# A change to a kernel

A Trainium2 kernel in raw Bass. Each change is traced through the code before it is run; then its result is given, and at the end why.

## The inputs

From the reference program:

~~~python
D_MODEL = 2048
BATCH = 1
SEQ = 256
DEPTH = 2
N_A_LAYERS = DEPTH // 2
N_B_LAYERS = DEPTH - N_A_LAYERS
RWKV_HEAD = 64
RWKV_HEADS = D_MODEL // RWKV_HEAD
D_DECAY_LORA = max(32, int(round(1.8 * D_MODEL ** 0.5 / 32)) * 32)
D_AAA_LORA = max(32, int(round(1.8 * D_MODEL ** 0.5 / 32)) * 32)
D_GATE_LORA = max(32, int(round(0.6 * D_MODEL ** 0.8 / 32)) * 32)
GN_EPS = 64e-5
MOBA_HEAD_DIM = 128
MOBA_HEADS = D_MODEL // MOBA_HEAD_DIM
MOBA_BLOCK = 256
MOBA_TOPK = 3
MOBA_Q_CHUNK = 32
NEG = -1e30
D_FF = ((8 * D_MODEL // 3 + 255) // 256) * 256
ALPHA = (2 * DEPTH) ** 0.25
BETA = (8 * DEPTH) ** -0.25
LN_EPS = 1e-5
kernel_name = "yoco_rwkv7_moba_deepnorm"
_drawn_inputs = setup_inputs
def setup_inputs(seed: int = 0) -> dict:
    key = jax.random.key(seed)
    ks = iter(jax.random.split(key, 40))
    f32 = jnp.float32
    D, F, H, N = D_MODEL, D_FF, RWKV_HEADS, RWKV_HEAD
    A, Bn = N_A_LAYERS, N_B_LAYERS
    HD = MOBA_HEADS * MOBA_HEAD_DIM
    def dense(shape, fan_in, scale=1.0):
        return jax.random.normal(next(ks), shape, f32) * (scale * fan_in ** -0.5)
    def noise(shape, s):
        return jax.random.normal(next(ks), shape, f32) * s
    ratio = jnp.arange(D, dtype=f32) / (D - 1)
    w0_base = -6.0 + 5.0 * ratio ** 0.85 + 0.5
    return {
        "x": jax.random.normal(next(ks), (BATCH, SEQ, D), f32),
        "a_mix": jax.random.uniform(next(ks), (A, 6, D), f32, 0.1, 0.9),
        "a_w_r": dense((A, D, D), D),
        "a_w_k": dense((A, D, D), D),
        "a_w_v": dense((A, D, D), D),
        "a_w_o": dense((A, D, D), D, BETA),
        "a_w0": w0_base[None, :] + noise((A, D), 0.1),
        "a_w1": dense((A, D, D_DECAY_LORA), D, 0.1),
        "a_w2": dense((A, D_DECAY_LORA, D), D_DECAY_LORA, 0.1),
        "a_a0": noise((A, D), 0.1),
        "a_a1": dense((A, D, D_AAA_LORA), D, 0.1),
        "a_a2": dense((A, D_AAA_LORA, D), D_AAA_LORA, 0.1),
        "a_g1": dense((A, D, D_GATE_LORA), D),
        "a_g2": dense((A, D_GATE_LORA, D), D_GATE_LORA),
        "a_k_k": 0.85 + noise((A, D), 0.02),
        "a_k_a": 1.0 + noise((A, D), 0.02),
        "a_r_k": -0.04 + noise((A, H, N), 0.02),
        "a_lnx_w": 1.0 + noise((A, D), 0.02),
        "a_lnx_b": noise((A, D), 0.02),
        "kv_w_k": dense((D, HD), D),
        "kv_w_v": dense((D, HD), D),
        "b_w_q": dense((Bn, D, HD), D),
        "b_w_o": dense((Bn, HD, D), HD, BETA),
        "ffn_w_gate": dense((DEPTH, D, F), D),
        "ffn_w_up": dense((DEPTH, D, F), D),
        "ffn_w_down": dense((DEPTH, F, D), F, BETA),
        "ln1_w": 1.0 + noise((DEPTH, D), 0.02),
        "ln1_b": noise((DEPTH, D), 0.02),
        "ln2_w": 1.0 + noise((DEPTH, D), 0.02),
        "ln2_b": noise((DEPTH, D), 0.02),
    }
def setup_inputs(seed=0):
    import zlib
    import numpy as np
    out = dict(_drawn_inputs(seed))
    spreads = {}
    factors = {'a_w1': 8.0,
     'a_w2': 8.0,
     'a_a0': 5.771,
     'a_a1': 8.0,
     'a_a2': 8.0,
     'a_k_k': 8.0,
     'a_k_a': 8.0,
     'a_r_k': 7.811,
     'a_lnx_w': 8.0,
     'a_lnx_b': 8.0}
    for name, (base, spread) in spreads.items():
        noise = np.random.default_rng([zlib.crc32(name.encode()), seed]).standard_normal(out[name].shape)
        drawn = base * np.exp(spread * noise) if base else spread * noise
        out[name] = __import__('jax').numpy.asarray(drawn.astype(out[name].dtype))
    for name, factor in factors.items():
        out[name] = (out[name] * factor).astype(out[name].dtype)
    return out
~~~

## The kernel

This version passes the check below. Parts that the changes do not touch are left out, as marked.

~~~python
from contextlib import ExitStack
import numpy as np
import concourse.bass as bass
from concourse import mybir
F32 = mybir.dt.float32
F32R = mybir.dt.float32r
ALU = mybir.AluOpType
ACT = mybir.ActivationFunctionType
AX = mybir.AxisListType
P = 128
D = 2048
T = 256
TT = T // P
# ... lines 14 to 30 left out
CHUNK = 64
PAIRS = D // P
GROUPS = PAIRS // 2
# ... lines 34 to 54 left out
LEVELS = 6
HEADS = 16
DEPTH = 2
ALPHA = float((2 * DEPTH) ** 0.25)
LN_EPS = 1e-5
# ... lines 60 to 63 left out
C_ID, C_TI, C_IND, C_I64, C_LM, C_AR, C_CAP = np.cumsum(
    [0, P, P, 2, CHUNK, LEVELS * CHUNK, 2 * CHUNK]).tolist()
C_END = C_CAP + 3 * P
def constants():
    i = np.arange(P)
    s, t = i[:, None], i[None, :]
    same = s // CHUNK == t // CHUNK
# ... lines 71 to 73 left out
    c[:, C_IND:C_IND + 2] = np.where(s // CHUNK == np.arange(2)[None, :], -DECAY, 0)
    s, t = i[:, None] % CHUNK, np.arange(CHUNK)[None, :]
    c[:, C_I64:C_I64 + CHUNK] = s == t
    for l in range(LEVELS):
        m = 2 ** l
        a, b = (s, t) if l else (t, s)
        c[:, C_LM + l * CHUNK:C_LM + (l + 1) * CHUNK] = (s == t) | ((a // (2 * m) == b // (2 * m)) & (a // m % 2 == 1) & (b // m % 2 == 0))
    c[:, C_AR:C_AR + CHUNK] = s < t
    c[:, C_AR + CHUNK:C_AR + 2 * CHUNK] = s <= t
# ... lines 83 to 98 left out
class Count:
    def __init__(self, sem):
        self.sem, self.base, self.n = sem, 0, 0
    def up(self, ins):
        ins.then_inc(self.sem, 1)
# ... lines 104 to 113 left out
def trunk(nc, x, rows, rwkv_rows, lora, w, consts, ln_rows, y):
    with ExitStack() as ctx:
        def sem(name):
            return ctx.enter_context(nc.semaphore(name))
        def sb(name, shape, dt=F32, stack=ctx):
            return stack.enter_context(nc.sbuf_tensor(name, shape, dt))
# ... lines 120 to 131 left out
        with ExitStack() as early:
            rec2 = sb("rec2", [P, 8192], stack=early)
# ... lines 134 to 150 left out
        ps = ctx.enter_context(nc.psum_tensor("ps", [P, 8, NB], F32))
# ... lines 152 to 171 left out
        LK = big[:, 16 * KB:96 * KB].rearrange("p (n x) -> p n x", n=2)
        rowsn = carve(big, 121 * KB, P)
        rowsl = carve(big, 122 * KB, P)
        xn = K_
        w1 = carve(big, 56 * KB, KT, LR)
        a1 = carve(big, 62 * KB, KT, LR)
        g1 = carve(big, 40 * KB, KT, LG)
        w2 = carve(big, 0, D)
        a2 = carve(big, 8 * KB, D)
        places = {"a2t": [a2t, 0, 28 * KB], "rec2": [rec2, 0, 8192]}
        def tmp(place, *shape):
            n = int(np.prod(shape))
            p = places[place]
            p[1] += n
            assert p[1] <= p[2], place
            return carve(p[0], p[1] - n, *shape)
        masks = carve(big, 121 * KB, C_CAP - C_TI)
        def mask(at, *shape):
            return carve(masks, at - C_TI, *shape)
        tri_i, ind, eye64 = mask(C_TI, P), mask(C_IND, 2), mask(C_I64, CHUNK)
        mask_lv, mask_ar = mask(C_LM, LEVELS, CHUNK), mask(C_AR, 2 * CHUNK)
# ... lines 193 to 199 stand in the diff
        S = tmp("a2t", 2, 3, CHUNK)
        PC = carve(pad_ring, 0, 3, 2, 4)
        y_sq = carve(big, 32 * KB, TT, 2 * P)
        parb, parw = carve(a2t, 28 * KB, 2, 2 * P), carve(a2t, 30 * KB, 2, 2 * P)
        g2p = [tmp("rec2", 2, 2 * P) for _ in range(3)]
        E = carve(big, 36 * KB, 2, TT, 2 * P)
        BH = (A_, K_)
        rk = carve(big, 32 * KB, NB)
        ntmp = carve(big, 36 * KB, TT, NB)
        zf = carve(big, 104 * KB + KB // 2, WHOLE * KC, T)
        rawf = raw[:].rearrange("p s k n -> p s (k n)").rearrange("p s (k n) -> p s k n", k=FK)
        H = carve(common, 0, TT, D)
        Zn = carve(common, 16 * KB, TT, D)
        hF = carve(a2t, KT * T, KT, T)
        gtmp = carve(common, 32 * KB, TT, NB)
        wb = carve(big, 40 * KB, 2, D)
        wb_last = carve(a2t, 0, 2, D)
        land = carve(big, 88 * KB, PLAIN, KC, NB)
        spare = alo.rearrange("p (s k m) t -> p s k (m t)", s=RING, k=KC)
        done = carve(held, 0, TT, D)
        done_k = [done[:, t, 0:KC * NB].rearrange("p (k n) -> p k n", k=KC) for t in range(TT)]
        held_hi = [spare[:, 0], spare[:, 2], done_k[0], carve(held, 32 * KB, KC, NB)]
        held_lo = [spare[:, 1], spare[:, 3], done_k[1], done[:, :, KC * NB:KC * NB + NB]]
        Kn = carve(big, 40 * KB, TT, D)
        Vn = carve(big, 56 * KB, TT, D)
        Qn = carve(big, 72 * KB, TT, D)
        okept = carve(big, 88 * KB, KEPT, 2, T)
        QKT = [carve(big, (100 + 4 * n) * KB, 2, 4 * P) for n in range(2)]
        Sm = [carve(big, (108 + 3 * n) * KB, 2, 3 * P) for n in range(2)]
        PT = [carve(big, (114 + 3 * n) * KB, 2, 3 * P) for n in range(2)]
        cap = carve(big, 120 * KB, 3 * P)
        raw_landed = [sem(f"raw_landed{s}") for s in range(RING)]
        hi_done, split_done, chunk_used = sem("hi_done"), sem("split_done"), sem("chunk_used")
        bank_free = [sem("bank_free0"), sem("bank_free1")]
        x_in = [sem(f"x_in{b}") for b in range(NJ)]
        rows_in, g1_in, wa2_in, id_in = (sem(n) for n in ("rows_in", "g1_in", "wa2_in", "id_in"))
        wa1_in = [sem("w1_in"), sem("a1_in")]
        xt_made, xt_copied, xx_done, rows_made = (
            sem(n) for n in ("xt_made", "xt_copied", "xx_done", "rows_made"))
        lmix_done, lora1_made, lora1_copied, ones_set, lora2_made, lora2_copied = (
            sem(n) for n in ("lmix_done", "lora1_made", "lora1_copied", "ones_set", "lora2_made", "lora2_copied"))
        mix_done, mixhi_done, act_ready = sem("mix_done"), sem("mixhi_done"), sem("act_ready")
# ... lines 242 to 252 stand in the diff
        g2_in = [sem(f"g2_in{s}") for s in range(3)]
        bonus_set, last_z = sem("bonus_set"), sem("last_z")
# ... lines 255 to 261 stand in the diff
        zt_kept, zhi_done, w_used = sem("zt_kept"), sem("zhi_done"), sem("w_used")
        tile_done = sem("tile_done")
        xhat_done, ln_tr, ln_aff, ln_hi, h_done = (sem(n) for n in ("xhat_done", "ln_tr", "ln_aff", "ln_hi", "h_done"))
        h_tr, hhi_done, hlo_done = (sem(n) for n in ("h_tr", "hhi_done", "hlo_done"))
        qk_tr, qkt_set, s_made, nm_set, p_set, p_normed, pt_made, pt_set, o_made, o_kept, ohi_set, olo_set, s_read = (
            sem(n) for n in ("qk_tr", "qkt_set", "s_made", "nm_set", "p_set", "p_normed", "pt_made", "pt_set", "o_made", "o_kept", "ohi_set", "olo_set", "s_read"))
        y_out = sem("y_out")
        block = ctx.enter_context(nc.Block())
        @block.sync
        def _(sp):
            def chunk(c, s, src):
                if not isinstance(c, int) or c >= RING:
                    sp.wait_ge(split_done, c - (RING - 1))
                sp.dma_start(raw[:, s], src.rearrange("(k p) n -> p k n", p=P)).then_inc(raw_landed[s], 16)
            def stream(c0, mats, kt, col):
                for n, m in enumerate(mats):
                    for j in range(kt // KC):
                        c = n * (kt // KC) + j
                        chunk(c0 + c, c % RING, m[j * KC * P:(j + 1) * KC * P, col])
            def stream_first(c0, m, done):
                for ch in range(CJ):
                    rows = m[ch * KC * P:(ch + 1) * KC * P, 0:NB]
# ... lines 284 to 371 left out
        def _(pool):
# ... lines 373 to 385 left out
            pool.wait_ge(xt_made, KT // KC)
# ... lines 387 to 409 left out
            def then(k, ins):
                pstep.up(ins)
# ... lines 412 to 422 left out
            def across(v):
                return v.unsqueeze(1).broadcast_to([P, TT, 2 * P])
            def bonus(g):
# ... lines 426 to 428 left out
                pool.wait_ge(lq[0]["uhw_made"], g + 1)
                wait_aside(1, lq[1]["uhw_made"], g + 1)
                pool.wait_ge(parb_in[g % 2], 16 * (g // 2 + 1))
                then(2, nc.gpsimd.tensor_tensor(heads(KN_), heads(V_), bsum[:, :, g * 4:(g + 1) * 4].unsqueeze(3).broadcast_to([P, TT, 4, HD]), ALU.mult))
# ... lines 433 to 464 left out
            pool.wait_ge(lq[0]["post_made"], GROUPS)
            wait_aside(6, lq[1]["post_made"], GROUPS)
# ... lines 467 to 478 left out
        def half(n):
            return slice(n * CHUNK, (n + 1) * CHUNK)
        @block.tensor
        def _(pe):
            mm, tr = nc.tensor.matmul, nc.tensor.transpose
            def chunk(c, ch, parity, kt, hi, lo):
                s = (ch + (CF * parity if kt == FT else 0)) % RING
                pe.wait_ge(split_done, c + (ch + 1))
                for k2 in range(KC):
                    k = ch * KC + k2
                    for t in range(TT):
                        o, tok = ps[:, 2 * parity + t, :], slice(t * P, (t + 1) * P)
                        mm(o, hi[:, k, tok], whi[:, s, k2, :], start=(k == 0), stop=False)
                        mm(o, hi[:, k, tok], wlo[:, s, k2, :], start=False, stop=False)
                        last = mm(o, lo[:, k, tok], whi[:, s, k2, :], start=False, stop=(k == kt - 1))
# ... lines 494 to 498 left out
            def last_job(c, u, kt, hi, lo):
# ... lines 500 to 504 left out
                for t in range(TT):
                    tok = slice(t * P, (t + 1) * P)
                    for ch in range(per - kept, per):
# ... lines 508 to 511 left out
                        for k2 in range(KC):
                            k = ch * KC + k2
                            mm(ps[:, 2 + t, :], hi[:, k, tok], wh[:, k2, :], start=False, stop=False)
                            mm(ps[:, 2 + t, :], hi[:, k, tok], wl[:, k2, :], start=False, stop=False)
                            last = mm(ps[:, 2 + t, :], lo[:, k, tok], wh[:, k2, :], start=False, stop=(k == kt - 1))
# ... lines 517 to 537 left out
            for g in range(KT // KC):
# ... lines 539 to 545 left out
                last.then_inc(xt_made, 1)
            pe.wait_ge(xt_copied, KT // KC)
            for n, (m, buf) in enumerate(((w1, L_), (a1, A_))):
                pe.wait_ge(wa1_in[n], 16)
                mx = buf.rearrange("p t (k n) -> p (t k) n", n=T)
                for k in range(KT):
                    if k % KC == 0:
                        pe.wait_ge(lmix_done, n * KT + k + KC)
                    last = mm(ps[0:LR, 4 + n, 0:T], m[:, k, :], mx[:, k, :], start=(k == 0), stop=(k == KT - 1))
# ... lines 555 to 557 left out
            for k in range(KT):
                pe.wait_ge(lmix_done, 2 * KT + k + 1)
                for m in range(2):
                    last = mm(ps[:, 6 + m, 0:T], g1[:, k, m * P:(m + 1) * P], mx[:, k, :], start=(k == 0), stop=(k == KT - 1))
# ... lines 562 to 564 left out
            for n in range(2 * NJ):
# ... lines 566 to 570 left out
                for t in range(TT):
                    last = mm(ps[:, 4 + 2 * (n % 2) + t, :], h[0:LR + 1, t * P:(t + 1) * P],
# ... lines 573 to 579 left out
            def decays(g):
                cs = slice(g * 2 * P, (g + 1) * 2 * P)
                if g:
                    for q in lq:
                        pe.wait_ge(q["g_set"], g)
                mm(ps[:, 4], tri_i, L_[:, :, cs], start=True, stop=True)
                for a in range(2):
                    for t in range(TT):
                        last = mm(ps[:, 6, 4 * a + 2 * t:4 * a + 2 * t + 2], L_[:, t, (2 * g + a) * P:(2 * g + a + 1) * P], ind, start=True, stop=True)
                last.then_inc(cum_made, 1)
            def transposes_of(g):
                for a, q in enumerate(lq):
                    if a == 0:
                        pe.wait_ge(nat_done, g + 1)
                    if g > 1:
                        pe.wait_ge(q["y_set"], g - 1)
# ... lines 596 to 605 left out
            def products(g, a):
                q = lq[a]
                pe.wait_ge(q["arT_set"], g + 1)
                pe.wait_ge(q["bkT_set"], g + 1)
                for x in range(2):
                    for t in range(TT):
                        for u in range(2):
                            for h in range(2):
                                last = mm(ps[half(u), 4 + 2 * a + h, (x * TT + t) * P:(x * TT + t + 1) * P], BK[half(h), a, x, t, half(u)],
                                          RI[g % 2][half(h), a, 2 * u + t, 0:2], start=True, stop=True)
                last.then_inc(q["g_made"], 1)
            def crossed(place, made):
                for j in range(4):
                    for a in (1, 0):
                        for u in range(2):
                            last = place(j, j // TT, j % TT, a, half(u), half(u if a else 1 - u))
                        if j == 3:
                            last.then_inc(lq[a][made], 1)
            def values(g):
                if g >= EARLY:
                    pe.wait_ge(fill_copied, g - EARLY + 1)
                for q in lq:
# ... lines 628 to 657 stand in the diff
            def chunks_of(g, a):
                q = lq[a]
                pe.wait_ge(q["uhw_set"], g + 1)
                if g + 2 < GROUPS:
                    pe.wait_ge(cum_read, g + 3)
                bank, own = (A_of(a), B_of(a)), G[g % 2]
                for t, u in ((1, 0), (0, 1)):
                    for h in range(2):
                        mm(bank[u][half(h), 2 * P:2 * P + CHUNK], UHW[half(u), a, h * TT + t, 1], own[half(u), a, 0, t, 1, h],
                           start=True, stop=False, skip_group_check=True)
                    for h in range(2):
                        mm(bank[u][half(h), 2 * P + CHUNK:3 * P], UHW[half(u), a, h * TT + t, 1], A_[half(u), t, columns(g, a, h)],
                           start=False, stop=False, skip_group_check=True)
                def entering(x, t, u, h):
                    to = P if t == 0 else P + CHUNK
                    rhs = V_[half(u), t, columns(g, a, h)] if x else UHW[half(u), a, h * TT + t, 0]
                    mm(bank[u][half(h), to:to + CHUNK], BH[x][half(u), t, columns(g, a, h)], rhs, start=False, stop=False, skip_group_check=True)
                for x in (1, 0):
                    for u in range(2):
                        for h in range(2):
                            entering(x, 0, u, h)
                    for h in range(2):
                        entering(x, 1, 0, h)
                        if x:
                            mm(bank[1][half(h), 3 * P:3 * P + CHUNK], UHW[half(1), a, h * TT + 1, 1], own[half(1), a, 0, 1, 1, h],
                               start=False, stop=False, skip_group_check=True)
                local(g, a, 0).then_inc(q["post_made"], 1)
            def local(g, a, cross):
                own = G[g % 2]
                for t in range(TT):
                    for x in (1, 0):
                        for u in range(2):
                            h = u ^ cross
                            rhs = V_[half(u), t, columns(g, a, h)] if x else UHW[half(u), a, h * TT + t, 0]
                            last = mm(ps[half(u), 4 + 2 * a + h, half(t)], own[half(u), a, x, t, 1, h], rhs,
                                      start=False, stop=False, skip_group_check=True)
                return last
            def state(g, c, aside=None):
                def entering(a, c):
                    t, u = c // 2, c % 2
                    for h in range(2):
                        last = mm(ps[half(u), 4 + 2 * a + h, half(t)], MQ[half(h), a, (1, 0, 2)[c - 1], half(0)], S[half(h), a, c - 1],
                                  start=False, stop=False, skip_group_check=True)
                    return last
                for a in (1, 0):
                    q = lq[a]
                    pe.wait_ge(q["s_set"], 3 * g + c)
                    if c == 3:
                        entering(a, 1)
                        entering(a, 3).then_inc(q["y_made"], 1)
# ... lines 708 to 712 left out
                    at = P if c == 1 else P + CHUNK
                    for h in range(2):
                        last = mm(ps[half(h), 4 + 2 * a + c % 2, at:at + CHUNK], MQ[half(h), a, 2 - c, half(1)], S[half(h), a, c - 1],
                                  start=False, stop=False, skip_group_check=True)
                    last.then_inc(q["s_made"], 1)
                    if a and aside:
                        aside()
            turn = [0, 0]
            def fill(n):
                for _ in range(n):
# ... lines 723 to 727 left out
                    if kind == "gate":
# ... lines 729 to 731 left out
                        last = mm(ps[:, 3, t * T:(t + 1) * T], hg[:, k, t * P:(t + 1) * P], g2p[g % 3][:, k],
# ... lines 733 to 735 left out
                    else:
# ... lines 737 to 741 left out
                        last = mm(ps[:, 3, t * T:(t + 1) * T], xxT[:, k, t * P:(t + 1) * P], rawf[:, s, k % FK],
# ... lines 743 to 757 left out
            def out_parts(n):
                for _ in range(n):
# ... lines 760 to 763 left out
                    last = mm(ps[:, t, :], zf[:, KC * g + k2, t * P:(t + 1) * P], raw[:, g, k2, :], start=(g == 0 and k2 == 0), stop=False)
# ... lines 765 to 767 left out
            def slot(s):
                more, old = s + 1 < GROUPS, s > 0
# ... lines 770 to 772 left out
                if not more:
# ... lines 774 to 776 left out
                if more:
# ... lines 778 to 800 left out
                if more:
                    transposes_of(s + 1)
                between("inner4")
                if not more:
                    for q in lq:
                        pe.wait_ge(q["y_set"], s)
# ... lines 807 to 809 left out
                if more:
# ... lines 811 to 815 left out
                if more:
# ... lines 817 to 821 left out
                if more:
# ... lines 823 to 864 left out
            for q in lq:
                pe.wait_ge(q["y_set"], GROUPS)
# ... lines 867 to 869 left out
            def z_chunk(e):
# ... lines 871 to 875 left out
                for k2 in range(KC):
                    k = ch * KC + k2
                    for t in range(TT):
                        o, tok, s = ps[:, 2 * b + t, :], slice(t * P, (t + 1) * P), e % RING
                        mm(o, ahi[:, k, tok], whi[:, s, k2, :], start=(b == 1 and k == 0), stop=False)
                        mm(o, ahi[:, k, tok], wlo[:, s, k2, :], start=False, stop=False)
                        last = mm(o, alo[:, k, tok], whi[:, s, k2, :], start=False, stop=(k == KT - 1))
# ... lines 883 to 888 left out
            def normed_job(n, name):
# ... lines 890 to 898 left out
                def plain(t, ch):
# ... lines 900 to 902 left out
                    for k2 in range(KC):
                        k = ch * KC + k2
                        last = mm(ps[:, t, :], hF[:, k, tok], raw[:, ch, k2, :], start=(k == 0), stop=False)
# ... lines 906 to 961 left out
            def scores(i):
# ... lines 963 to 966 left out
                for h in range(2):
                    mm(ps[:, 6 + h, 0:P], qkt[:, h, 0:P], qkt[:, h, 2 * P:3 * P], start=True, stop=True)
                    last = mm(ps[:, 6 + h, P:3 * P], qkt[:, h, P:2 * P], qkt[:, h, 2 * P:4 * P], start=True, stop=True)
                last.then_inc(s_made, 1)
# ... lines 971 to 978 left out
            def heads_out(i):
# ... lines 980 to 985 left out
                for h in range(2):
                    hs = slice((2 * i + h) * P, (2 * i + h + 1) * P)
                    mm(ps[:, 6 + h, 0:T], Vn[:, 0, hs], pt[:, h, 0:2 * P], start=True, stop=False, skip_group_check=True)
                    last = mm(ps[:, 6 + h, P:T], Vn[:, 1, hs], pt[:, h, 2 * P:3 * P], start=False, stop=True, skip_group_check=True)
                last.then_inc(o_made, 1)
            def out_chunk(e):
# ... lines 992 to 996 left out
                for k2 in range(KC):
                    k = ch * KC + k2
                    for t in range(TT):
                        o, tok, s = ps[:, 2 * b + t, :], slice(t * P, (t + 1) * P), e % RING
                        mm(o, ahi[:, k, tok], whi[:, s, k2, :], start=(k == 0), stop=False)
                        mm(o, ahi[:, k, tok], wlo[:, s, k2, :], start=False, stop=False)
                        last = mm(o, alo[:, k, tok], whi[:, s, k2, :], start=False, stop=(k == KT - 1))
# ... lines 1004 to 1040 left out
        def _(act):
            A = nc.scalar.activation
            def split_hi(c, u, n):
                for ch in range(n):
# ... lines 1045 to 1052 left out
                    nc.scalar.copy(whi[:, s], src).then_inc(hi_done, 1)
            act.wait_ge(rows_made, 2)
            nc.scalar.copy(mixT[:], ps[:, 0, 0:6 * KT]).then_inc(bank_free[0], 1)
            nc.scalar.copy(lnT[:], ps[:, 2, 0:P]).then_inc(bank_free[1], 1)
            for g in range(KT // KC):
                act.wait_ge(xt_made, g + 1)
                nc.scalar.copy(xT[:, g * KC:(g + 1) * KC, 1:T + 1], ps[:, 4 + g % 4, :].rearrange("p (k t) -> p k t", k=KC)).then_inc(xt_copied, 1)
            split_hi(0, 0, RING)
            def operand_hi(n, g):
                act.wait_ge(mix_done, n * (KT // KC) + g + 1)
                nc.scalar.copy(ahi[:, g * KC:(g + 1) * KC], xxT[:, g * KC:(g + 1) * KC] if n == 2 else mtmp[:, g % 2]).then_inc(mixhi_done, 1)
# ... lines 1064 to 1066 left out
            nc.scalar.copy(ha[0:LR], ps[0:LR, 5, 0:T]).then_inc(lora1_copied, 1)
# ... lines 1068 to 1079 left out
            def project(c0, n, dst, col=0):
                with act.Fori(0, n // 2) as i:
                    for b in range(2):
                        split_hi(i * (2 * CJ) + (c0 + b * CJ + RING), i * (2 * CJ // RING) + (c0 + b * CJ + RING) // RING, CJ)
                        act.wait_ge(chunk_used, i * (2 * CJ) + (c0 + (b + 1) * CJ))
                        nc.scalar.copy(dst[:, :, bass.ds(i * (2 * NB) + (col + b * NB), NB)], ps[:, 2 * b:2 * b + 2, :]).then_inc(bank_free[b], 1)
# ... lines 1086 to 1097 left out
            def evacuate(c0, b, dst):
                act.wait_ge(chunk_used, c0 + (b + 1) * CJ)
                nc.scalar.copy(dst[:, :, b * NB:(b + 1) * NB], ps[:, 2 * (b % 2):2 * (b % 2) + 2, :]).then_inc(bank_free[b % 2], 1)
# ... lines 1101 to 1122 left out
                    evacuate(n * NJ * CJ, NJ - 1, dst)
            project_first(0, K_, {1: 0, 2: 1})
            project_first(1, R_, {0: 2, 1: 3})
            project_first(2, V_, {})
            act.wait_ge(bank_free[0], 6)
            act.wait_ge(bank_free[1], 6)
            def turned(g, a):
                q = lq[a]
                act.wait_ge(q["tr_made"], g + 1)
                nc.scalar.copy(RI[g % 2][:, a, :, 0:2].rearrange("p j n c -> p n j c"),
                               ps[:, 4 + 2 * a].rearrange("p (n j c) -> p n j c", n=2, j=4)).then_inc(q["arT_set"], 1)
                if g:
                    act.wait_ge(q["g_made"], g)
                nc.scalar.copy(BK[:, a], ps[:, 5 + 2 * a].rearrange("p (n t c) -> p n t c", n=2, t=TT)).then_inc(q["bkT_set"], 1)
            def move(dst, src):
                nc.scalar.copy(dst[half(1)], src[half(0)])
                return nc.scalar.copy(dst[half(0)], src[half(1)])
            def value_part(g, a):
                q = lq[a]
                act.wait_ge(q["av_made"], g + 1)
                dst = L_[:, :, (2 * g + a) * P:(2 * g + a + 1) * P].rearrange("p t (h c) -> p h t c", h=2)
# ... lines 1144 to 1165 stand in the diff
            def solutions(g, a):
                q = lq[a]
                act.wait_ge(q["uhw_made"], g + 1)
                src = ps[:, 5 + 2 * a].rearrange("p (j n c) -> p j n c", j=4, n=2)
                (nc.scalar.copy(UHW[:, a], src) if a else move(UHW[:, a], src)).then_inc(q["uhw_set"], 1)
            def outputs(g):
                for a in (1, 0):
                    q = lq[a]
                    act.wait_ge(q["y_made"], g + 1)
                    nc.scalar.copy(R_[:, :, (2 * g + a) * P:(2 * g + a + 1) * P].rearrange("p t (h i) -> p h t i", h=2),
                                   ps[:, 4 + 2 * a:6 + 2 * a, 0:P].rearrange("p h (t i) -> p h t i", t=TT)).then_inc(q["y_set"], 1)
            def keep_gate(g):
                act.wait_ge(gate_made, g + 1)
                nc.scalar.copy(L_[:, :, g * 2 * P:(g + 1) * 2 * P], ps[:, 3, :].rearrange("p (t c) -> p t c", t=TT)).then_inc(gate_kept, 1)
            def keep_zt(g, bank):
                act.wait_ge(z_tr, g + 1)
                nc.scalar.copy(zf[:, KC * g:KC * (g + 1)], ps[:, bank, :].rearrange("p (k t) -> p k t", k=KC)).then_inc(zt_kept, 1)
            for a in range(2):
# ... lines 1184 to 1190 stand in the diff
                more = s + 1 < GROUPS
                if s:
                    solutions(s - 1, 1)
                if s == 7:
                    outer(s, 1, lambda: (keep_gate(3), solutions(s - 1, 0)))
                else:
                    outer(s, 1, (lambda: solutions(s - 1, 0)) if s else None)
                if s and more:
                    own_decays(s + 1)
                if s == 7:
                    keep_gate(4)
                outer(s, 2)
                if s == 7:
                    keep_gate(5)
                if s in (0, 5):
                    keep({0: 4, 5: 6}[s])
                outer(s, 3)
                if s:
                    outputs(s - 1)
                if s == 7:
                    keep_gate(6)
                if more:
                    turned(s + 1, 0)
                outer(s, 4)
                if s == 7:
                    for g, bank in ((0, 4), (1, 6), (2, 5)):
                        keep_zt(g, bank)
                if s in (2, 6):
                    keep({2: 5, 6: 7}[s])
                if more:
                    turned(s + 1, 1)
# ... lines 1222 to 1229 stand in the diff
                    for a in (1, 0):
                        value_part(s + 1, a)
                if s:
                    squares(s - 1)
                if s + 2 < GROUPS:
                    decays(s + 2)
            keep_zt(3, 4)
            for a in (1, 0):
                solutions(GROUPS - 1, a)
            keep_gate(GROUPS - 1)
            outputs(GROUPS - 1)
            c = PH["wo"][0]
            def z_hi(g, src):
                k = slice(g * KC, (g + 1) * KC)
                if g >= WHOLE:
                    act.wait_ge(z_tr, g + 1)
                nc.scalar.copy(ahi[:, k], src).then_inc(zhi_done, 1)
            def z_bank(bank):
                return ps[:, bank, :].rearrange("p (k t) -> p k t", k=KC)
            z_hi(4, z_bank(2))
            z_hi(5, z_bank(3))
# ... lines 1251 to 1266 left out
            def norm_affine(n, c0):
                def affine(t):
                    for b in range(NJ):
                        act.wait_ge(ln_tr, (n * TT + t) * NJ + b + 1)
                        for k2 in range(4):
                            k = 4 * b + k2
                            ins = A(hF[:, k, t * P:(t + 1) * P], ps[:, 4 + b, k2 * P:(k2 + 1) * P], ACT.Identity,
                                    scale=lnT[:, (n * 2) * KT + k:(n * 2) * KT + k + 1],
                                    bias=lnT[:, (n * 2 + 1) * KT + k:(n * 2 + 1) * KT + k + 1])
                            if t == 0 and k < PLAIN:
                                ins.then_inc(hi_done, 1)
                        ins.then_inc(ln_aff, 1)
# ... lines 1279 to 1281 left out
                nc.scalar.copy(whi[:, PLAIN], raw[:, PLAIN]).then_inc(hi_done, 1)
                affine(1)
            def held_out():
                act.wait_ge(bank_free[0], (PH["down1"][1] + NJ - 2) // 2 + 2)
                for ch in range(CHUNKS - 2 * RING, CHUNKS):
# ... lines 1287 to 1290 left out
                    nc.scalar.copy(whi[:, s] if late else held_hi[ch - CHUNKS + 2 * RING], raw[:, s]).then_inc(hi_done, 1)
# ... lines 1292 to 1319 left out
            for b in range(2):
# ... lines 1321 to 1324 left out
                nc.scalar.copy(Kn[:, :, b * NB:(b + 1) * NB], ps[:, 2 * b:2 * b + 2, :]).then_inc(bank_free[b], 1)
# ... lines 1326 to 1328 left out
            def keep_q(b):
                act.wait_ge(chunk_used, q0 + (b + 1) * CJ)
                nc.scalar.copy(Qn[:, :, b * NB:(b + 1) * NB], ps[:, 2 * (b % 2):2 * (b % 2) + 2, :]).then_inc(bank_free[b % 2], 1)
# ... lines 1332 to 1338 left out
            def keep_pt(i):
                act.wait_ge(pt_made, i + 1)
                nc.scalar.copy(PT[i % 2], ps[:, 4:6, 0:3 * P]).then_inc(pt_set, 1)
            def keep_out(i):
                act.wait_ge(o_made, i + 1)
                if i < KEPT:
                    nc.scalar.copy(okept[:, i], ps[:, 6:8, 0:T]).then_inc(o_kept, 1)
                    return
                act.wait_ge(chunk_used, min(PH["ao"][0], PH["ao"][0] - CJ + i + 1))
                nc.scalar.copy(ahi[:, 2 * i:2 * i + 2], ps[:, 6:8, 0:T]).then_inc(ohi_set, 1)
            def hand_over(i):
                act.wait_ge(chunk_used, PH["ao"][0] - CJ + i + 1)
                nc.scalar.copy(ahi[:, 2 * i:2 * i + 2], okept[:, i]).then_inc(ohi_set, 1)
# ... lines 1352 to 1385 left out
        def _(dve):
            V = nc.vector
            step = Count(dve_step)
            def then(ins):
                step.up(ins)
# ... lines 1391 to 1427 left out
            def mix(n, m, g):
# ... lines 1429 to 1432 left out
                for k2 in range(KC):
                    k = g * KC + k2
                    ins = mixed(xxT[:, k] if n == 2 else mtmp[:, g % 2, k2], m, k)
                ins.then_inc(mix_done, 1)
# ... lines 1437 to 1440 left out
            def normalise(n, part):
# ... lines 1442 to 1445 left out
                def by_head(m, v, op):
                    for t in range(TT):
                        last = V.tensor_tensor(m[:, t].rearrange("p (h i) -> p h i", i=HD), m[:, t].rearrange("p (h i) -> p h i", i=HD),
                                               v[:, 8 * t:8 * (t + 1)].unsqueeze(2).broadcast_to([P, 8, HD]), op)
# ... lines 1450 to 1455 left out
                elif part == 1:
                    dve.wait_ge(sq_done, n + 1)
                    for t in range(TT):
                        last = V.tensor_reduce(nr[0][:, 8 * t:8 * (t + 1)], ntmp[:, t].rearrange("p (h i) -> p h i", i=HD), AX.X, ALU.add)
# ... lines 1460 to 1469 left out
            def bonus(n):
# ... lines 1471 to 1475 left out
                for t in range(TT):
                    last = V.tensor_reduce(bsum[:, t, n * 8:(n + 1) * 8], ntmp[:, t].rearrange("p (h i) -> p h i", i=HD), AX.X, ALU.add)
                last.then_inc(nk_done, 1)
            def bcast_row(v):
                return v.unsqueeze(1).broadcast_to([P, TT, v.shape[-1]])
# ... lines 1481 to 1507 left out
                splits(NJ * CJ, b, asides)
            splits_and_mix(2, 3)
            for b, asides in enumerate(([lambda: None, lambda: None, lambda: bonus(2)], [lambda: bonus(3)])):
                splits(2 * NJ * CJ, b, asides, 4 if b < SOLID - 1 else 2)
            def blank(g):
                own = G[g]
                for l in range(2):
                    last = V.memset(own[:, l, :, :, 0:2].rearrange("p x t n h c -> p (x t) (n h c)"), 0.0)
                then(last)
                for l in range(2):
                    for t in range(TT):
                        last = V.tensor_copy(own[:, l, 0, t, 0], eye64.unsqueeze(1).broadcast_to([P, 2, CHUNK]))
                then(last)
            def masked_products(g, a):
                q = lq[a]
                dve.wait_ge(q["g_made"], g + 1)
                for h in range(2):
                    last = V.copy_predicated(G[g % 2][:, a, :, :, 0:2, h].rearrange("p x t n c -> p (x t) n c"),
                                             mask_ar.bitcast(mybir.dt.uint32).rearrange("p (n c) -> p n c", n=2).unsqueeze(1).broadcast_to([P, 4, 2, CHUNK]),
                                             ps[:, 4 + 2 * a + h, :].rearrange("p (b n c) -> p b n c", b=4, n=2))
                last.then_inc(q["g_set"], 1)
# ... lines 1529 to 1550 stand in the diff
                V.tensor_tensor(MQ[:, a, 0:2], ps[:, 4 + 2 * a:6 + 2 * a, 2 * P:3 * P], ri[:, a, 1:3, 1:3].rearrange("p j n c -> p j (n c)"), ALU.add)
                V.tensor_tensor(MQ[:, a, 2, 0:CHUNK], ps[:, 5 + 2 * a, 3 * P:3 * P + CHUNK], ri[:, a, 3, 1], ALU.add)
                V.tensor_scalar(S[:, a, 0], ps[:, 4 + 2 * a, P:P + CHUNK], PC[:, g % 3, a, 0:1], None, ALU.mult).then_inc(q["s_set"], 1)
            def state(g, c):
                at = P if c == 1 else P + CHUNK
                for a in (1, 0):
                    q = lq[a]
                    dve.wait_ge(q["s_made"], 2 * g + c)
                    V.tensor_scalar(S[:, a, c], ps[:, 4 + 2 * a + c % 2, at:at + CHUNK], PC[:, g % 3, a, c:c + 1], None,
                                    ALU.mult).then_inc(q["s_set"], 1)
            def group_norm(i, part):
                cs = slice(i * 2 * P, (i + 1) * 2 * P)
                yv = R_[:, :, cs]
                def heads(v):
                    return v.rearrange("p t (h i) -> p t h i", i=HD)
                def per_head(v):
                    return v.rearrange("p (t h) -> p t h", t=TT).unsqueeze(3).broadcast_to([P, TT, 4, HD])
                if part == 0:
                    for q in lq:
                        dve.wait_ge(q["y_set"], i + 1)
                    then(V.tensor_reduce(gsm[:, 0].rearrange("p (t h) -> p t h", t=TT), heads(yv), AX.X, ALU.add))
                    then(V.tensor_scalar(gsm[:, 1], gsm[:, 0], 1.0 / HD, None, ALU.mult))
                elif part == 1:
                    V.tensor_tensor(heads(yv), heads(yv), per_head(gsm[:, 1]), ALU.subtract).then_inc(y_centred, 1)
                elif part == 2:
                    dve.wait_ge(y_squared, i + 1)
                    then(V.tensor_reduce(gsm[:, 0].rearrange("p (t h) -> p t h", t=TT), heads(y_sq), AX.X, ALU.add))
# ... lines 1578 to 1589 left out
            for ri in RI:
                V.tensor_copy(ri[:, :, :, 2].rearrange("p l j c -> p (l j) c"), eye64.unsqueeze(1).broadcast_to([P, 8, CHUNK]))
# ... lines 1592 to 1596 left out
            for s in range(GROUPS):
                more = s + 1 < GROUPS
# ... lines 1599 to 1619 left out
                if more:
                    masked_products(s + 1, 0)
                inner(s, 5)
                if more:
# ... lines 1624 to 1700 left out
            def last_block(c0, kt, n, t):
# ... lines 1702 to 1707 left out
                ins = V.scalar_tensor_tensor(out=Zn[:, t, cs], in0=H[:, t, cs], scalar=ALPHA, in1=ps[:, 2 + t, :], op0=ALU.mult, op1=ALU.add)
                if t == 0 and c_next == CHUNKS:
                    then(ins)
                elif t == 0:
                    ins.then_inc(split_done, 1)
                    dve.wait_ge(split_done, c_next + 1)
                else:
                    ins.then_inc(bank_free[1], 1)
# ... lines 1716 to 1720 left out
                ins = V.tensor_scalar(hx, mv[:, t, 1:2], LN_EPS, -0.5, ALU.add, ALU.mult)
                if c_next < CHUNKS:
                    ins.then_inc(split_done, 1)
# ... lines 1724 to 1795 left out
            def keep_qkt(i):
                dve.wait_ge(qk_tr, i + 1)
                if i >= 2:
                    dve.wait_ge(s_made, i - 1)
                V.tensor_copy(QKT[i % 2], ps[:, 4:6, :]).then_inc(qkt_set, 1)
            def maxima(i):
                sm, mx = Sm[i % 2], asm[i % 2][:, 0]
                dve.wait_ge(s_made, i + 1)
                if i >= 2:
                    dve.wait_ge(pt_made, i - 1)
                V.tensor_tensor(sm, ps[:, 6:8, 0:3 * P], cap.unsqueeze(1).broadcast_to([P, 2, 3 * P]), ALU.min).then_inc(s_read, 1)
                dve.wait_ge(s_read, i + 1)
                V.tensor_reduce(mx[:, 0], sm[:, :, 0:P], AX.X, ALU.max)
                then(V.tensor_reduce(mx[:, 1], sm[:, :, P:3 * P], AX.X, ALU.max))
                V.tensor_scalar(mx, mx, NEG / SCALE, -SCALE, ALU.max, ALU.mult).then_inc(nm_set, 1)
            def norm_probs(i):
# ... lines 1812 to 1814 left out
                V.tensor_tensor(sm[:, :, 0:P], sm[:, :, 0:P], rs[:, 0].unsqueeze(2).broadcast_to([P, 2, P]), ALU.mult)
                V.tensor_tensor(sm[:, :, P:3 * P], sm[:, :, P:3 * P], rs[:, 1].unsqueeze(2).broadcast_to([P, 2, 2 * P]),
# ... lines 1817 to 1886 left out
~~~

## The check

Each version is built for the chip and then run in the instruction-level simulator with its race detector on. The run must end, and the outputs must be finite and agree with the reference within bounds. A version can fail by a data race, a semaphore race, a deadlock, NaN or inf, wrong values, a read of memory that it has not written, or a refusal by the build. The simulator fills memory that was never written with NaN and refuses most reads of bytes that still belong to an earlier tile.

## Change 1, to the kernel above

~~~diff
--- before.py
+++ after.py
@@ -193,7 +193,7 @@
         G = [tmp(place, 8 * 4 * CHUNK).rearrange("p (l x t n h c) -> p l x t n h c", l=2, x=2, t=TT, n=2, h=2) for place in ("rec2", "a2t")]
         RI = [tmp(place, 2, 4, 3, CHUNK) for place in ("rec2", "a2t")]
         XT = [tmp(place, 2, 4 * CHUNK) for place in ("rec2", "a2t")]
-        X, Z, XS = tmp("rec2", 2, 4 * CHUNK), tmp("rec2", 2, 4 * CHUNK), tmp("rec2", 4 * CHUNK)
+        X, Z = tmp("rec2", 2, 4 * CHUNK), tmp("rec2", 2, 4 * CHUNK)
         BK = tmp("rec2", 2, 2, TT, P)
         UHW = tmp("a2t", 2, 4, 2, CHUNK)
         MQ = tmp("a2t", 2, 3, P)
@@ -242,11 +242,10 @@
         dve_step = sem("dve_step")
         masks_in, h0_in, wb_in, cap_in = (sem(n) for n in ("masks_in", "h0_in", "wb_in", "cap_in"))
         cum_made, cum_read, decay_done, nat_done = (sem(n) for n in ("cum_made", "cum_read", "decay_done", "nat_done"))
-        ix_set, iz_made, iz_set, ixt_made, ixt_set, first_set, moved = (
-            sem(n) for n in ("ix_set", "iz_made", "iz_set", "ixt_made", "ixt_set", "first_set", "moved"))
         y_centred, y_squared = sem("y_centred"), sem("y_squared")
         names = ("tr_made arT_set bkT_set g_made g_set av_made av_set uhw_made uhw_set "
-                 "post_made s_made s_set y_made y_set")
+                 "post_made s_made s_set y_made y_set "
+                 "first_set x_set inv_made z_set xt_made xt_set")
         lq = [{n: sem(f"lane{s}_{n}") for n in names.split()} for s in range(2)]
         zz_done, idle_set, y_normed, pool_step = (sem(n) for n in ("zz_done", "idle_set", "y_normed", "pool_step"))
         parb_in, parw_in = ([sem(f"{n}{s}") for s in range(2)] for n in ("parb_in", "parw_in"))
@@ -255,7 +254,6 @@
         npar_in, rk_in, sq_asked, sq_done = (sem(n) for n in ("npar_in", "rk_in", "sq_asked", "sq_done"))
         fill_landed = [sem(f"fill_landed{s}") for s in range(RING)]
         fill_used, fill_copied = sem("fill_used"), sem("fill_copied")
-        ix_turned, xt_kept = sem("ix_turned"), sem("xt_kept")
         nk_done = sem("nk_done")
         gate_made, gate_kept = sem("gate_made"), sem("gate_kept")
         z_tr, z_tr_done = sem("z_tr"), sem("z_tr_done")
@@ -628,30 +626,28 @@
                     pe.wait_ge(q["g_set"], g + 1)
                 crossed(lambda j, h, t, a, u, v: mm(B_of(a)[v, half(j)], G[g % 2][u, a, 1, t, 0, h], V_[u, t, columns(g, a, h)],
                                                     start=True, stop=True), "av_made")
-            def quarters(place):
+            def lane(place):
                 for j in range(4):
-                    for a in range(2):
-                        for u in range(2):
-                            last = place(j, j // TT, j % TT, a, half(u), half(u ^ a))
+                    for u in range(2):
+                        last = place(j, j // TT, j % TT, u)
                 return last
             def inner(g, l):
-                if l == 1 and g:
-                    pe.wait_ge(ixt_set, 5 * g)
-                pe.wait_ge(ix_set, 5 * g + l)
-                quarters(lambda j, h, t, a, u, v: mm(ps[v, a, half(j)], G[g % 2][u, a, 0, t, 0, h], X[u, a, half(j)],
-                                                     start=True, stop=True)).then_inc(iz_made, 1)
+                for a in (1, 0):
+                    q = lq[a]
+                    pe.wait_ge(q["x_set"], 5 * g + l)
+                    lane(lambda j, h, t, u: mm(ps[half(u), a, half(j)], G[g % 2][half(u), a, 0, t, 0, h], X[half(u), a, half(j)],
+                                               start=True, stop=True)).then_inc(q["inv_made"], 1)
             def outer(g, l):
-                if l == 1:
-                    pe.wait_ge(moved, g + 1)
-                else:
-                    pe.wait_ge(ixt_set, 5 * g + l - 1)
-                pe.wait_ge(iz_set, 5 * g + l)
-                quarters(lambda j, h, t, a, u, v: mm(ps[u, 2 * a, (1 - a) * T + j * CHUNK:(1 - a) * T + (j + 1) * CHUNK], Z[v, a, half(j)],
-                                                     XS[v, half(j)] if a else XT[g % 2][v, 0, half(j)],
-                                                     start=True, stop=True)).then_inc(ixt_made, 1)
+                for a in (1, 0):
+                    q = lq[a]
+                    if g or l > 1:
+                        pe.wait_ge(q["xt_set"], 5 * g + l - 1)
+                    pe.wait_ge(q["z_set"], 5 * g + l)
+                    lane(lambda j, h, t, u: mm(ps[half(u), 2 * a, (1 - a) * T + j * CHUNK:(1 - a) * T + (j + 1) * CHUNK], Z[half(u), a, half(j)],
+                                               XT[g % 2][half(u), a, half(j)], start=True, stop=True)).then_inc(q["xt_made"], 1)
             def solutions(g):
-                pe.wait_ge(ixt_set, 5 * (g + 1))
                 for q in lq:
+                    pe.wait_ge(q["xt_set"], 5 * (g + 1))
                     pe.wait_ge(q["av_set"], min(g + 2, GROUPS))
                 crossed(lambda j, h, t, a, u, v: mm(B_of(a)[v, j * P:(j + 1) * P], XT[g % 2][u, a, half(j)], LK[u, :, t * D + at(g, a, h):t * D + at(g, a, h) + HD],
                                                     start=True, stop=True), "uhw_made")
@@ -1144,22 +1140,15 @@
                 src = ps[:, 5 + 2 * a, 0:2 * P].rearrange("p (h t c) -> p h t c", h=2, t=TT)
                 (nc.scalar.copy(dst, src) if a else move(dst, src)).then_inc(q["av_set"], 1)
             def outer(g, l, aside=None):
-                act.wait_ge(ixt_made, 5 * g + l)
-                if l < 5:
-                    nc.scalar.copy(XT[g % 2][:, 0], ps[:, 0, T:2 * T]).then_inc(xt_kept, 1)
-                    if aside:
-                        aside()
-                    act.wait_ge(ix_turned, 4 * g + l)
-                    move(XS, ps[:, 2, 0:T]).then_inc(ixt_set, 1)
-                else:
-                    nc.scalar.copy(XT[g % 2][:, 0], ps[:, 0, T:2 * T])
-                    nc.scalar.copy(XT[g % 2][:, 1], ps[:, 2, 0:T]).then_inc(ixt_set, 1)
+                for a in (1, 0):
+                    q = lq[a]
+                    act.wait_ge(q["xt_made"], 5 * g + l)
+                    nc.scalar.copy(XT[g % 2][:, a], ps[:, 2 * a, (1 - a) * T:(2 - a) * T]).then_inc(q["xt_set"], 1)
+                if aside:
+                    aside()
             def keep(g):
                 act.wait_ge(fill_used, (g - EARLY + 1) * (KT // FK))
                 nc.scalar.copy(V_[:, :, g * 2 * P:(g + 1) * 2 * P], ps[:, 3, :].rearrange("p (t c) -> p t c", t=TT)).then_inc(fill_copied, 1)
-            def first(g):
-                act.wait_ge(first_set, g + 1)
-                move(XS, XT[g % 2][:, 1]).then_inc(moved, 1)
             def squares(g):
                 act.wait_ge(y_centred, g + 1)
                 A(y_sq, R_[:, :, g * 2 * P:(g + 1) * 2 * P], ACT.Square).then_inc(y_squared, 1)
@@ -1184,7 +1173,6 @@
                 turned(0, a)
             for a in range(2):
                 value_part(0, a)
-            first(0)
             decays(1)
             own_decays(1)
             for s in range(GROUPS):
@@ -1222,8 +1210,6 @@
                 if s == 2:
                     keep_gate(0)
                 outer(s, 5)
-                if more:
-                    first(s + 1)
                 if s in (2, 6):
                     keep_gate({2: 1, 6: 2}[s])
                 if more:
@@ -1529,22 +1515,22 @@
             def first_block(g, a):
                 q = lq[a]
                 dve.wait_ge(q["g_set"], g + 1)
-                ins = V.tensor_tensor(XT[g % 2][:, a].rearrange("p (h t c) -> p h t c", h=2, t=TT),
-                                      G[g % 2][:, a, 0, :, 0].rearrange("p t h c -> p h t c"),
-                                      mask_lv[:, 0].unsqueeze(1).unsqueeze(1).broadcast_to([P, 2, TT, CHUNK]), ALU.mult)
-                if a:
-                    ins.then_inc(first_set, 1)
-                    dve.wait_ge(first_set, g + 1)
-                    V.transpose(X.rearrange("p l c -> p (l c)"), XT[g % 2].rearrange("p l c -> p (l c)")).then_inc(ix_set, 1)
+                V.tensor_tensor(XT[g % 2][:, a].rearrange("p (h t c) -> p h t c", h=2, t=TT),
+                                G[g % 2][:, a, 0, :, 0].rearrange("p t h c -> p h t c"),
+                                mask_lv[:, 0].unsqueeze(1).unsqueeze(1).broadcast_to([P, 2, TT, CHUNK]), ALU.mult).then_inc(q["first_set"], 1)
+                dve.wait_ge(q["first_set"], g + 1)
+                V.transpose(X[:, a], XT[g % 2][:, a]).then_inc(q["x_set"], 1)
             def inner(g, l):
-                dve.wait_ge(iz_made, 5 * g + l)
-                V.tensor_tensor(Z.rearrange("p l (j c) -> p l j c", c=CHUNK), ps[:, 0:2, 0:4 * CHUNK].rearrange("p l (j c) -> p l j c", c=CHUNK),
-                                mask_lv[:, l].unsqueeze(1).unsqueeze(1).broadcast_to([P, 2, 4, CHUNK]), ALU.mult).then_inc(iz_set, 1)
+                for a in (1, 0):
+                    q = lq[a]
+                    dve.wait_ge(q["inv_made"], 5 * g + l)
+                    V.tensor_tensor(Z[:, a].rearrange("p (j c) -> p j c", c=CHUNK), ps[:, a, 0:4 * CHUNK].rearrange("p (j c) -> p j c", c=CHUNK),
+                                    mask_lv[:, l].unsqueeze(1).broadcast_to([P, 4, CHUNK]), ALU.mult).then_inc(q["z_set"], 1)
             def outer(g, l):
-                dve.wait_ge(ixt_made, 5 * g + l)
-                V.transpose(X[:, 1], ps[:, 2, 0:T]).then_inc(ix_turned, 1)
-                dve.wait_ge(xt_kept, 4 * g + l)
-                V.transpose(X[:, 0], ps[:, 0, T:2 * T]).then_inc(ix_set, 1)
+                for a in (1, 0):
+                    q = lq[a]
+                    dve.wait_ge(q["xt_made"], 5 * g + l)
+                    V.transpose(X[:, a], ps[:, 2 * a, (1 - a) * T:(2 - a) * T]).then_inc(q["x_set"], 1)
             def transitions(g, a):
                 q, ri = lq[a], RI[g % 2]
                 dve.wait_ge(q["post_made"], g + 1)
~~~

### Trace

1. Hunks in order.
- Buffers: `XS` leaves `rec2`; `X` and `Z` stay. The region shrinks by 256 columns.
- Semaphores: `ix_set`, `iz_made`, `iz_set`, `ixt_made`, `ixt_set`, `first_set`, `moved`, `ix_turned` and `xt_kept` go (9). Six names per lane arrive (12).
- PE: `quarters` becomes `lane`; `inner` writes bank `a`, columns 0:256; `outer` writes bank 2 columns 0:256 (lane 1) and bank 0 columns 256:512 (lane 0). `solutions` waits on both lanes' `xt_set`.
- ACT: `outer` copies bank `2 * a` to `XT[g % 2][:, a]` per lane; `aside` runs last. `first` and its calls go.
- DVE: `first_block`, `inner` and `outer` work per lane.

2. Space and names. `tmp` asserts an upper limit only, and `rec2` loses columns, so the assert still holds. The new semaphores are dictionary entries named `lane0_xt_made` and so on, distinct from the outer `xt_made`. The net growth is three; the total cannot be formed from the printed lines.

3. Does lane 1 still compute the same numbers without the crossing? Before, lane 1 took rows `half(u)` to output `half(u ^ 1)`, and `Z` lay crossed, so the second factor had to be `XS`, the swapped `XT`. Then `outer` wrote back to `ps[u, ...]`. Now `G`, `X`, `Z` and `XT` all use `half(u)`. The mask rows depend on the partition modulo 64, so `mask_lv` is the same for either half. The values agree. `mask_lv[:, l].unsqueeze(1).broadcast_to([P, 4, CHUNK])` matches the rank of the other operands. `V.transpose(X[:, a], XT[g % 2][:, a])` covers 256 columns, just as the removed transposes from PSUM did. Transposing the lanes separately does not change 32x32 blocks.

4. Counts. `x_set` per lane: one from `first_block`, plus one per DVE `outer`. The old `4 * g + l` count on `ix_turned`, and the old ACT branch for `l == 5` without it, put DVE `outer` at l = 1..4. That gives 5 per group. For g=0, `inner(0, 1)` waits 1 (`first_block`) and `inner(0, 5)` waits 5 (after outer 4). For g=3, `inner(3, 1)` waits 16 = 15 + 1. For g=7, l=5 waits 40. `inv_made`, `z_set`, `xt_made` and `xt_set` each rise 5 per group, matching `5 * g + l`; `solutions(7)` waits 40. Each semaphore is raised by a single engine. No count is out of reach.

5. Can the moved `aside` lock up? On ACT, both lanes' `xt_set` rise before `aside()` waits `uhw_made`, so PE `outer(g, 2)` is released at least as freely as before. PE `solutions(g)` needs `xt_set` 5(g+1), given by ACT's `outer(g, 5)`, which precedes the next slot's `solutions` on ACT. The PE slot body is partly left out, but no printed prerequisite forms a cycle.

6. SBUF hazards. ACT overwrites `XT[:, a]` after `xt_made`, which follows the PE reads of it. DVE overwrites `X[:, a]` after `xt_made`, and PE had read `X` in `inner`, earlier in its in-order matmul stream. `Z[:, a]` is rewritten after the next `inv_made`, which lies behind the previous PE `outer`. The first `XT` read by PE `outer(g, 1)` has `first_block`'s write behind it: `x_set` follows the wait on `first_set`, and `inner` waited `x_set`. These bytes are ordered.

7. PSUM readers of the outer result. At g=0, l=1, lane 1, PE raises `xt_made` to 1. ACT does `act.wait_ge(q["xt_made"], 5 * g + l)` and copies `ps[:, 2 * a, ...]`, bank 2 columns 0:256. DVE does `dve.wait_ge(q["xt_made"], 5 * g + l)` and transposes the same bank 2 columns 0:256. Is either made to wait for the other? The removed code had `act.wait_ge(ix_turned, 4 * g + l)` before ACT touched bank 2 and `dve.wait_ge(xt_kept, 4 * g + l)` before DVE touched bank 0, so the two engines took turns. Neither has a successor. Both reads span all 128 partitions of one bank and are released by one increment. The Trainium skill's PSUM page counts reads against reads by ScalarE and VectorE on one bank and quadrant as a `PSUM_COLLISION`. Lane 0 repeats it on bank 0 columns 256:512. It recurs at l = 1..4 in all eight groups.

8. PSUM writer against reader. After DVE's lane 0 transpose at g=0, l=1, `x_set` of lane 0 is 2. PE `inner(0, 2)` for a=0 waits only `x_set >= 2` and writes `ps[half(u), 0, 0:256]`, bank 0. ACT may still be copying `ps[:, 0, 256:512]`, also bank 0, for `xt_set`. Does an earlier wait cover it? PE's last wait on lane 0's `xt_set` lies in `outer(0, 1)`, skipped for g=0 and l=1; `outer(0, 2)` waits `xt_set >= 1` only after `inner(0, 2)` has been issued. Nothing orders the ACT read before the PE write. Before, `ix_set` rose only after DVE had waited `xt_kept`, which covered ACT's bank 0 copy. The columns are disjoint, but the PSUM page says a different address in the same bank and quadrant still collides.

9. The group boundary. The old `if l == 1 and g: pe.wait_ge(ixt_set, 5 * g)` guarded bank 0 between ACT's `outer(g-1, 5)` copy and PE `inner(g, 1)`. The new `inner` waits `x_set` 5g+1 from `first_block(g)`, which depends on `g_set`. For g=1, `x_set >= 6` carries nothing about ACT's fifth copy. Whether some earlier PE wait in the slot covers it falls in left-out lines; step 8 does not need it.

10. Do the inner products add further conflicts? Lane 1's inner goes to bank 1 and its outer to bank 2, so ACT's bank 2 copy does not meet PE's bank 1 write. The next bank 2 write waits `xt_set` and `z_set`. DVE's read of bank 0 for `Z` ends before `z_set`, which PE `outer` waits for. Two PE row tiles `half(0)` and `half(1)` write different quadrants of a bank. These close.

11. Weighing. Arithmetic, counts and SBUF order hold. Two PSUM faults remain: ACT and DVE are released together onto one bank at the first `outer`, met first; then PE may write bank 0 under ACT's copy. The forecast is a bank conflict between unordered accesses. The remaining doubt is that the first pair only reads and the second touches disjoint columns, so a detector that compares bytes alone would see neither.

Verdict before the run: it fails with a data race (chance of passing: 30 in 100).

### Result

The version failed with a data race.

~~~text
PsumBankConflict: PSUM bank conflict (core 0): Activation READ(ps) and the earlier DVE READ(ps) both use PSUM bank 2, partitions 0-31, and nothing orders them: the earlier instruction is DVE instruction #336 and engine Activation is only synchronized with DVE instructions through #334.
Prior Instruction I-15075 : DVE StreamTranspose wait:S[lane1_xt_made]>=1 out=[dt.float32@rec2_set+4352:[[8192, 128], [1, 256]]] in=[dt.float32@ps_set+1024:[[4096, 128], [1, 256]]]  update:S[lane1_x_set]++1
Current Instruction I-12479 : ACT TensorCopy wait:S[lane1_xt_made]>=1 out=[dt.float32@rec2_set+3840:[[8192, 128], [1, 256]]] in=[dt.float32@ps_set+1024:[[4096, 128], [1, 256]]]  update:S[lane1_xt_set]++1
~~~

## Trying a fix

Step 7 found it: DVE #336, lane 1's StreamTranspose, and ACT's TensorCopy both leave on lane1_xt_made >= 1 and read bank 2; ACT is ordered only through #334. DVE must follow `xt_set`, which also closes step 8; step 9 needs lane 0's boundary wait.

~~~diff
--- before.py
+++ after.py
@@ -635,4 +635,6 @@
                 for a in (1, 0):
                     q = lq[a]
+                    if a == 0 and l == 1 and g:
+                        pe.wait_ge(q["xt_set"], 5 * g)
                     pe.wait_ge(q["x_set"], 5 * g + l)
                     lane(lambda j, h, t, u: mm(ps[half(u), a, half(j)], G[g % 2][half(u), a, 0, t, 0, h], X[half(u), a, half(j)],
@@ -1530,5 +1532,5 @@
                 for a in (1, 0):
                     q = lq[a]
-                    dve.wait_ge(q["xt_made"], 5 * g + l)
+                    dve.wait_ge(q["xt_set"], 5 * g + l)
                     V.transpose(X[:, a], ps[:, 2 * a, (1 - a) * T:(2 - a) * T]).then_inc(q["x_set"], 1)
             def transitions(g, a):
~~~

ACT's copy precedes each transpose, and `x_set` then carries both reads to PE before it writes bank 0 again. At a boundary, ACT's fifth copy precedes `inner(g, 1)`. Each `xt_set` reaches 5 per group, so the counts fit, and the removed `xt_kept` and `ixt_set` waits had similar edges, so a deadlock is unlikely. The remaining risk is the left-out position of `first_block`, which now overwrites each lane of `X` separately. Chance of passing: 82 in 100.

The patched version passed the check.

The run confirms that the order of ACT and DVE on the outer results is cured; the patched version was not run on a chip. The sentence "DVE must follow `xt_set`" is too strong: either order of the two reads would cure their conflict. The order chosen also lets lane 0's `x_set` carry ACT's bank 0 copy to PE; with ACT second, PE's `inner` would need a wait for lane 0's `xt_set` of its own. The boundary hunk was not tested alone, so the try left open whether it was needed.

## Why change 1 failed

The deciding rule is in the Trainium skill's PSUM page: ScalarE and VectorE may not use one bank and quadrant unordered, even when both only read. The page measured such overlapping reads raising `PSUM_COLLISION` with mostly wrong data, so on a chip these reads can return wrong data when they overlap. Before the change, `ix_turned` put ACT after DVE on bank 2, and `xt_kept` put DVE after ACT on bank 0.

The trace in hindsight. The forecast was right, and step 7 decided it. The result settles step 11's doubt that a detector might see no conflict between two reads. It does not settle steps 8 and 9, PE writing bank 0 beside ACT's copy: neither was run to a report, and whether step 9's pair was already ordered depends on left-out slot lines. Step 10 closed its question too early: DVE's read of bank 0 for lane 0's `Z` at g=0, l=2 follows only PE's unordered write, so it too was unordered against ACT's first bank 0 copy. The patched version closes all of these: DVE's lane 0 transpose waits for `xt_set`, so `x_set` carries ACT's copy to PE, and `pe.wait_ge(q["xt_set"], 5 * g)` covers the group boundary. Step 4's counts of DVE `outer` calls and step 5's claim of no cycle also rested partly on left-out lines; the patched version's pass bears them out for that version.

To carry over. When a change replaces shared semaphores with per-lane ones, list each removed wait that ordered two of TensorE, ScalarE and VectorE on one PSUM bank and quadrant, and check that every such pair still has an order, two readers and accesses to disjoint columns included.
